# A change to a kernel

A Trainium2 kernel in raw Bass. Each change is traced through the code before it is run; then its result is given, and at the end why.

## The inputs

From the reference program:

~~~python
D_MODEL = 1024
BATCH = 1
SEQ = 1024
DEPTH = 1
DEC_BATCH = 1
DEC_SEQ = 64
PAST_LEN = 256
CHUNK = 64
MIX_WIDTH = D_MODEL
RWKV_WIDTH = MIX_WIDTH // 2
RWKV_HEAD = 64
RWKV_HEADS = RWKV_WIDTH // RWKV_HEAD
DECAY_LORA = 32
AAA_LORA = 32
GATE_LORA = 64
GLA_WIDTH = MIX_WIDTH - RWKV_WIDTH
GLA_HEADS = 4
GLA_DV = GLA_WIDTH // GLA_HEADS
GLA_DK = GLA_DV // 2
GLA_KEY_WIDTH = GLA_HEADS * GLA_DK
GLA_GATE_RANK = 16
GLA_TAU = 16.0
RWKV_PROJ = 3 * RWKV_WIDTH + DECAY_LORA + AAA_LORA + GATE_LORA
GLA_PROJ = 2 * GLA_KEY_WIDTH + GLA_WIDTH + GLA_GATE_RANK + GLA_WIDTH
IN_PROJ = RWKV_PROJ + GLA_PROJ
N_GROUPS = 4
EXPERTS_PER_GROUP = 4
N_EXPERTS = N_GROUPS * EXPERTS_PER_GROUP
TOP_K = 2
D_EXPERT = 512
RMS_EPS = 1e-6
LNX_EPS = 64e-5
kernel_name = "rwkv7_gla_hier_moe_streaming_step"
~~~

The reference program's inputs, by name, type and shape:

~~~text
x_prompt: float32 [1, 1024, 1024]
x_sample: float32 [1, 64, 1024]
c_prompt: float32 [1, 1024]
c_sample: float32 [1, 1024]
state_rwkv_shift: float32 [1, 1, 1664]
state_rwkv_wkv: float32 [1, 1, 8, 64, 64]
state_gla_kv: float32 [1, 1, 4, 64, 128]
w_ada: float32 [1, 1024, 6144]
b_ada: float32 [1, 6144]
norm1_g: float32 [1, 1024]
norm2_g: float32 [1, 1024]
w_in: float32 [1, 1024, 3216]
mu_shift: float32 [1, 1664]
w0: float32 [1, 512]
w_decay_up: float32 [1, 32, 512]
a0: float32 [1, 512]
w_a_up: float32 [1, 32, 512]
w_g_up: float32 [1, 64, 512]
k_k: float32 [1, 512]
k_a: float32 [1, 512]
r_k: float32 [1, 8, 64]
lnx_w: float32 [1, 512]
lnx_b: float32 [1, 512]
w_gla_gate_up: float32 [1, 16, 256]
b_gla_gate: float32 [1, 256]
gla_norm_g: float32 [1, 512]
w_out: float32 [1, 1024, 1024]
w_router_group: float32 [1, 1024, 4]
b_router_group: float32 [1, 4]
w_router_expert: float32 [1, 1024, 16]
b_router_expert: float32 [1, 16]
w_expert_gate: float32 [1, 16, 1024, 512]
w_expert_up: float32 [1, 16, 1024, 512]
w_expert_down: float32 [1, 16, 512, 1024]
w_ada_final: float32 [1024, 2048]
b_ada_final: float32 [2048]
normf_g: float32 [1024]
~~~

## The kernel

This version passes the check below. Parts that the changes do not touch are left out, as marked.

~~~python
from contextlib import ExitStack
import concourse.bass as bass
from concourse import mybir
F32 = mybir.dt.float32
I32 = mybir.dt.int32
U32 = mybir.dt.uint32
ALU = mybir.AluOpType
ACT = mybir.ActivationFunctionType
AX_X = mybir.AxisListType.X
P = 128
D = 1024
KT = D // P
SEQ = 1024
DEC = 64
T = SEQ + DEC
NP = SEQ // P
NT = NP + 1
# ... lines 18 to 37 left out
TAIL_AT = tail_places()
T_TAIL = NE
# ... lines 40 to 60 left out
def build(nc, a, o, debug=None):
    ctx = ExitStack()
    with ctx:
        def sem(name):
            return nc.alloc_semaphore(name=name)
# ... lines 66 to 69 left out
        d = {
            "scores": dram("block_scores", (2, 16, 4 * DIAG)),
            "inverse": dram("block_inverse", (2, 64, 256)),
            "mod": dram("mod_rows", (2, 8 * D)),
            "feat": dram("feature_major", (F_TILES * P, T)),
            "x1": dram("x_after_mixer", (T, D)),
            "h2": dram("moe_input", (T, D)),
            "y": dram("expert_rows", (NTILE * P, D)),
        }
        banks = ctx.enter_context(nc.psum_tensor("banks", [P, 8 * 512], F32))
        psum = [banks[:, 512 * i:512 * i + 512] for i in range(8)]
        c = {
            "ident": sb("ident", [P, P]), "ones": sb("ones", [P, P]), "headones": sb("headones", [P, P]),
            "after": sb("after", [P, P]),
# ... lines 84 to 96 left out
            "slots": sb("slots", [P, NT, 2], I32),
            "block_expert": sb("block_expert", [1, NBO + 1], I32),
            "share": sb("share", [P, NT, 2]),
            "shifts": sb("shifts", [P, 13, 2]),
            "by_place": sb("by_place", [P, 2, NE]),
            "strict16": sb("strict16", [P, 16, 16]),
# ... lines 103 to 108 stand in the diff
                c["xT"] = xT
                modulation_block(nc, a, d, c, psum)
                projection_block(nc, a, d, c, banks)
            recurrence_block(nc, a, o, d, c, psum)
        with nc.sbuf_tensor("final_rows", [P, 2, 3, D], F32) as final_rows:
            experts_block(nc, a, d, c, psum, final_rows)
# ... lines 115 to 123 left out
def substitution(pool, U, N, V, part, strict, ident, m, then, last):
    G_ = pool
    then(G_.tensor_tensor(N[0:m], U[0:m], strict[0:m], ALU.mult))
    then(G_.tensor_tensor(V[0:m], N[0:m], ident[0:m], ALU.add))
    for r in range(14, 0, -1):
        shape = [m, r, 15 - r]
        to = part[0:m, 0:r * (15 - r)].rearrange("p (s t) -> p s t", s=r)
        rows = V[0:m, 0:r, r + 1:16]
        then(G_.tensor_tensor(to, N[0:m, 0:r, r:r + 1].to_broadcast(shape), V[0:m, r:r + 1, r + 1:16].to_broadcast(shape), ALU.mult))
        add = G_.tensor_tensor(rows, rows, to, ALU.add)
# ... lines 134 to 136 left out
def keep_running(pe, bank, ident, count):
    for _ in range(count):
        pe.matmul(bank[:, 0:P], ident[:, :], ident[:, :], start=True, stop=True)
def over4(mask):
    return mask.unsqueeze(1).to_broadcast([mask.shape[0], 4, mask.shape[1]])
def need(eng, sem, value):
    if not isinstance(value, int) or value > 0:
        eng.wait_ge(sem, value)
def reg(eng, value):
    return value if isinstance(value, int) else eng.to_reg(value)
def modulation_block(nc, a, d, c, psum):
    with nc.cleanup_on_exit(), ExitStack() as ctx:
        def sem(name):
            return nc.alloc_semaphore(name=name)
# ... lines 151 to 155 left out
        cs = sb("cs", [2, D])
        ce = sb("ce", [2, D])
        cT = c["cT"]
        prow = sb("prow", [P, P])
        xin = sb("xin", [P, NT, D])
        sq = sb("sq", [P, D])
# ... lines 162 to 170 left out
        w_loaded = [[sem(f"w_loaded{g}{i}") for i in range(2)] for g in range(2)]
        x_loaded = [sem(f"x_loaded{n}") for n in range(NT)]
        c_loaded = sem("c_loaded")
        first_loaded = sem("first_loaded")
        b_loaded = sem("b_loaded")
        brow_zeroed = sem("brow_zeroed")
        p_loaded = sem("p_loaded")
        consts_made = sem("consts_made")
        by_place_made = sem("by_place_made")
        ident_made = sem("ident_made")
        mask_step = sem("mask_step")
        c_step = sem("c_step")
        c_turned = sem("c_turned")
        cT_ready = sem("cT_ready")
        p_turned = sem("p_turned")
        p_read = sem("p_read")
        mod_done = sem("mod_done")
        row_ready = sem("row_ready")
        row_turned = sem("row_turned")
        modT_read = sem("modT_read")
        squared = sem("squared")
        rstd_ready = sem("rstd_ready")
        log_ready = sem("log_ready")
        xn_ready = sem("xn_ready")
        x_turned = [sem(f"x_turned{i}") for i in range(2)]
        x_read = [sem(f"x_read{i}") for i in range(2)]
        scale_ready = sem("scale_ready")
        eps_made = sem("norm_eps_made")
# ... lines 199 to 206 left out
        cT_zeroed = sem("cT_zeroed")
        block = ctx.enter_context(nc.Block())
        @block.sync
        def _(sp):
# ... lines 211 to 216 left out
            for g in range(2):
                for half in range(2):
                    sp.dma_start(W[:, g, 4 * half:4 * half + 4, :], wa[:, 4 * half:4 * half + 4, 1024 * g:1024 * g + 1024]).then_inc(w_loaded[g][half], 16)
# ... lines 220 to 222 left out
        def _(pool):
# ... lines 224 to 234 left out
            nc.gpsimd.affine_select(out=c["ident"][:, :], in_=c["ones"][:, :], pattern=[[1, P]], compare_op=ALU.is_equal,
# ... lines 236 to 251 left out
            for p_ in range(NE):
                for i, v in enumerate((S_MAIN + TAILS[p_], T_TAIL * P - S_MAIN + TAIL_AT[p_])):
# ... lines 254 to 259 left out
        def _(pe):
            pe.wait_ge(ident_made, 1)
            pe.wait_ge(c_step, 4)
            for k in range(KT):
                mm = pe.transpose(psum[6][:, 2 * k:2 * k + 2], cs[:, k * P:(k + 1) * P], c["ident"][0:2, 0:2])
            mm.then_inc(c_turned, 1)
            pe.wait_ge(cT_ready, 1)
            def x_tile(n):
                m = rows_of(n)
                pe.wait_ge(xn_ready, n + 1)
                for h in range(2):
                    need(pe, x_read[h], n - 1)
                    for q in range(4):
                        mm = pe.transpose(x_b[n % 2][h][:, q * P:q * P + m], xin[0:m, n, (4 * h + q) * P:(4 * h + q + 1) * P],
                                          c["ident"][0:m, 0:m])
                    mm.then_inc(x_turned[h], 1)
            def mod_group(g):
                for q in range(KT):
                    if q % 4 == 0:
                        if g or q:
                            keep_running(pe, psum[2], c["ident"], 8)
# ... lines 281 to 285 left out
            def turn_row(g):
                pe.wait_ge(row_ready, g + 1)
                for h in range(2):
                    mm = pe.transpose(row_b[g][:, P * h:P * h + P], modrow[:, g, P * h:P * h + P], c["ident"][:, :])
# ... lines 290 to 293 left out
            pe.transpose(psum[7][:, 0:NPAR], prow[0:NPAR, :], c["ident"][0:NPAR, 0:NPAR]).then_inc(p_turned, 1)
# ... lines 295 to 301 left out
        def _(act):
# ... lines 303 to 310 left out
            def rstd_of(n):
# ... lines 312 to 316 left out
                nc.scalar.activation(rstd[0:m, n:n + 1], ss[0:m, n:n + 1], ACT.Ln, scale=1.0 / D, bias=eps[0:m, :]).then_inc(log_ready, 1)
# ... lines 318 to 335 left out
        def _(dve):
# ... lines 337 to 363 left out
            for half in range(2):
                q = slice(64 * half, 64 * half + 64)
                nc.vector.tensor_copy(c["ident64"][q, :], c["ident"][q, q]).then_inc(mask_step, 1)
# ... lines 367 to 369 left out
            for half in range(2):
                q = slice(64 * half, 64 * half + 64)
# ... lines 372 to 384 left out
def projection_block(nc, a, d, c, banks):
    with nc.cleanup_on_exit(), ExitStack() as ctx:
        sems = {}
        def sg(name):
            if name not in sems:
                sems[name] = nc.alloc_semaphore(name=name)
            return sems[name]
# ... lines 392 to 396 left out
        up = sb("up", [P, P])
# ... lines 398 to 420 left out
        X1 = slice(0, SEQ)
        X2 = slice(SEQ, T)
        H_SPANS = ((0, slice(0, 352)), (0, slice(352, SEQ)), (1, X2))
# ... lines 424 to 428 left out
        feat = d["feat"]
# ... lines 430 to 442 left out
        def mod_piece(j, u):
            if u < 2:
                at = 2 * D + D * j + 512 * u
                return w_ada, a["b_ada"], at, at
            return w_fin, b_fin, 512 * LAST_FINAL, 6 * D + 512 * LAST_FINAL
        def of_bank(first, i, rows=P):
            three = banks[0:rows, 512 * first:512 * first + 1536].rearrange("p (c t) -> p c t", c=3)
            return three[:, 0:2, 0:352] if i == 0 else three[:, 2, 0:T - 704]
        def of_row(buf, i, rows=slice(0, P), at=0):
            if i == 0:
                return buf[rows, at:at + 704].rearrange("p (c t) -> p c t", c=2)
            return buf[rows, at + 704:at + T]
# ... lines 455 to 459 left out
        def _(sp):
# ... lines 461 to 503 left out
                if j < NJ - 1:
                    up_load(j + 1)
                else:
                    mod_load(j, 2)
            for name in ("va0", "vb0", "ga0", "gb0", "va1", "q1", "k1", "ga1", "gb1", "vb1"):
# ... lines 509 to 515 stand in the diff
            sp.wait_ge(sg("ada_done"), PIECES)
            for n in "ABKRWG":
                sp.wait_ge(sg("stored_" + n), 16 * NJ)
            sp.wait_ge(sg("stored_V"), 16 * NJ)
            fetch(0, F_QD)
            store("K", F_KI + 1, NJ + 2)
            store("W", F_SG + 2, NJ + 2)
            for n in "AR":
                sp.wait_ge(sg("stored_" + n), 16 * (NJ + 2))
            for n in "BK":
                sp.wait_ge(sg("stored_" + n), 16 * (NJ + 1))
            sp.wait_ge(sg("last_K_stored"), 16)
            fetch(F_QD, F_EARLY)
            store("G", F_SG + 3, NJ + 2)
# ... lines 530 to 537 stand in the diff
            nc.gpsimd.memset(gate_up[:, :, :], 0.0).then_inc(sg("gate_up_zeroed"), 1)
            nc.gpsimd.memset(reset[:, :], 1.0).then_inc(sg("reset_filled"), 1)
            for n in "rkv":
                nc.gpsimd.memset(raw[n][:, 0:1], 0.0).then_inc(sg("reset_filled"), 1)
            pool.wait_ge(sg("reset_filled"), 4)
            nc.gpsimd.memset(tiles(reset)[:, :, 0:1], 0.0).then_inc(sg("reset_made"), 1)
# ... lines 544 to 562 left out
            def store(n, row, src, ready):
                need(pool, sg("made_" + n), ready)
                pool.dma_start(feat[bass.ds(row * P, P), :], src[:, :]).then_inc(sg("stored_" + n), 16)
# ... lines 566 to 570 left out
            def features(j):
# ... lines 572 to 577 left out
                pool.dma_start(feat[bass.ds((F_V + j) * P, P), :], mix["v"][:, :]).then_inc(sg("stored_V"), 16)
# ... lines 579 to 606 left out
        def out_of(first, i, rows=P):
            lo, hi = CHUNKS[i]
            return banks[0:rows, 512 * (first + i):512 * (first + i) + hi - lo]
        @block.tensor
        def _(pe):
            def project(dst, w):
                for i, (lo, hi) in enumerate(CHUNKS):
# ... lines 614 to 616 left out
            def raise_rank(dst, lo_row, hi_row, src):
                for i, (lo, hi) in enumerate(CHUNKS):
                    mm = pe.matmul(out_of(dst, i), up[lo_row:hi_row, :], src[lo_row:hi_row, lo:hi], start=True, stop=True)
                return mm
            def head_sums(dst, src):
                for i, (lo, hi) in enumerate(CHUNKS):
# ... lines 623 to 635 left out
            def raise_two(src):
                for i, (lo, hi) in enumerate(CHUNKS):
# ... lines 638 to 642 left out
            for i, (lo, hi) in enumerate(CHUNKS):
# ... lines 644 to 647 left out
            def diagonal(j, g):
# ... lines 649 to 652 left out
                q = slice(64 * g, 64 * g + 64)
                for u in range(2):
                    for v in range(1 + u):
                        at = slice(64 * v, 64 * v + 64) if u else slice(SEQ, T)
# ... lines 657 to 698 left out
            def gate_rank(p):
                pe.wait_ge(sg("dg_made"), 1)
                pe.wait_ge(sg("gate_up_loaded"), 128)
                for i, (lo, hi) in enumerate(CHUNKS):
# ... lines 703 to 707 left out
            for i, (lo, hi) in enumerate(CHUNKS):
# ... lines 709 to 733 left out
            keep_running(pe, mod_bank, c["ident"], 17)
        @block.scalar
        def _(act):
# ... lines 737 to 746 left out
            def take(n, src, done, index):
                need(act, sg(n + "_mixed"), done * 2)
# ... lines 749 to 852 left out
        def _(dve):
# ... lines 854 to 860 left out
            def token_mix(n, dst, mu, done, index, step):
# ... lines 862 to 867 left out
                nc.vector.scalar_tensor_tensor(dst[:, X1], df[:, X1], mu, r[:, 1:SEQ + 1], ALU.mult, ALU.add).then_inc(sg(done), 1)
                nc.vector.scalar_tensor_tensor(dst[:, X2], df[:, X2], mu, r[:, SEQ + 2:], ALU.mult, ALU.add).then_inc(sg(done), 1)
# ... lines 870 to 889 left out
            token_mix("v", kk, par[:, PC["mu"] + 12:PC["mu"] + 13], "lora_mixed", slice(12, 13), 0)
# ... lines 891 to 994 left out
def recurrence_block(nc, a, o, d, c, psum):
    with nc.cleanup_on_exit(), ExitStack() as ctx:
        sems = {}
        def sg(name):
            if name not in sems:
                sems[name] = nc.alloc_semaphore(name=name)
            return sems[name]
        def sb(name, shape, dt=F32):
            return ctx.enter_context(nc.sbuf_tensor("mixer_" + name, shape, dt))
        ident, ones, headones = c["ident"], c["ones"], c["headones"]
# ... lines 1005 to 1019 left out
        S, Ss = sb("S", [P, NJ, 64]), sb("Ss", [P, NJ, P])
# ... lines 1021 to 1023 left out
        w_out = sb("w_out", [P, KT, D])
# ... lines 1025 to 1028 left out
        rows = sb("rows", [P, 3, D])
        rows_s = sb("rows_s", [P, 3, 512])
        HALF = ((slice(0, DEC), slice(0, 512)), (slice(DEC, P), slice(512, D)))
        x, x1, h2 = [sb(n, [P, D]) for n in ("x", "x1", "h2")]
# ... lines 1033 to 1040 left out
        st = sb("st", [P, 4])
        x_all = [a["x_prompt"].rearrange("a t d -> (a t) d"), a["x_sample"].rearrange("a t d -> (a t) d")]
        feat = d["feat"].rearrange("(f p) t -> p f t", p=P)
        GATE, SCALE, SHIFT = 0, 1, 2
        block = ctx.enter_context(nc.Block())
        def w(eng, name, value):
            need(eng, sg(name), value)
# ... lines 1048 to 1059 left out
        def head(h):
            return h // 2, slice(64 * (h % 2), 64 * (h % 2) + 64)
        def halves(m):
            return [slice(0, 64), slice(64, P)][:m // 64]
        def lanes(n0):
            return slice(0, DEC if n0 == 1 else P)
# ... lines 1066 to 1077 left out
        def _(sp):
            def store(n):
                w(sp, "x1_made", 2 * (n + 1))
                sp.dma_start(d["x1"][(n - 1) * P:n * P, :], x1[:, :]).then_inc(sg("x1_stored"), 16)
                w(sp, "h2_made", n + 1)
                sp.dma_start(d["h2"][(n - 1) * P:n * P, :], h2[:, :]).then_inc(sg("h2_stored"), 16)
            def store_sample():
                w(sp, "x1_made", 2)
                for (q, cols), name in zip(HALF, ("x1_stored", "x1_half_stored")):
                    sp.dma_start(d["x1"][T - DEC:T, cols], x1[q, 0:512]).then_inc(sg(name), 16)
                w(sp, "h2_made", 1)
                for (q, cols), name in zip(HALF, ("h2_stored", "h2_half_stored")):
                    sp.dma_start(d["h2"][T - DEC:T, cols], h2[q, 0:512]).then_inc(sg(name), 16)
            def load_feats(n):
                u, cols = n % 2, slice((n - 1) * P, n * P)
                w(sp, "O_done", n - 1)
                w(sp, "Y_done", n - 1)
                for lo, hi in ((0, 20), (28, 36)):
                    sp.dma_start(feats[u][:, lo:hi, :], feat[:, lo:hi, cols]).then_inc(sg(f"feats{u}_loaded"), 16)
            def load_gates(n):
                u, cols = n % 2, slice((n - 1) * P, n * P)
                w(sp, "yg_made", n - 1)
                w(sp, "yr_made", n - 1)
                for lo, hi in ((20, 28), (36, 40)):
                    sp.dma_start(feats[u][:, lo:hi, :], feat[:, lo:hi, cols]).then_inc(sg(f"gates{u}_loaded"), 16)
# ... lines 1103 to 1118 left out
            def load_sample():
                for (q, cols), name in zip(HALF, ("x_loaded", "x_half_loaded")):
                    sp.dma_start(x[q, 0:512], x_all[1][:, cols]).then_inc(sg(name), 16)
            def second_feats(lo, hi, name):
                sp.dma_start(feats[1][:, lo:hi, :], feat[:, lo:hi, 0:P]).then_inc(sg(name), 16)
# ... lines 1124 to 1126 left out
            def row(i, at):
                sp.dma_start(rows[:, i, :], d["mod"][0:1, at * D:(at + 1) * D].to_broadcast([P, D])).then_inc(sg("rows_loaded"), 16)
                for q, cols in HALF:
                    sp.dma_start(rows_s[q, i, :], d["mod"][1:2, at * D + cols.start:at * D + cols.stop].to_broadcast([DEC, 512])).then_inc(sg("rows_loaded"), 16)
# ... lines 1131 to 1143 left out
            def third_loads():
                part_of_w_out(2)
                part_of_w_out(3)
                sp.dma_start(h2[:, :], a["norm2_g"].to_broadcast([P, D])).then_inc(sg("rows_loaded"), 16)
                for q, cols in HALF:
                    sp.dma_start(x1[q, 0:512], a["norm2_g"][:, cols].to_broadcast([DEC, 512])).then_inc(sg("rows_loaded"), 16)
                row(SCALE, 4)
                row(GATE, 2)
                row(SHIFT, 3)
# ... lines 1153 to 1157 left out
            def states_out(i, count):
                wkv_out, gla_out = ((o[3], o[4]), (o[6], o[7]))[i]
                w(sp, "wkv_turned", count)
                sp.dma_start(wkv_out.rearrange("l b h v k -> v (l b h) k"), wkv[0:64, i, :].rearrange("v (h k) -> v h k", h=8)).then_inc(sg("states_out"), 16)
                w(sp, "G_kept", count)
                g_out = gla_out.rearrange("l b (p q) k v -> q k (l b p) v", q=2)
# ... lines 1164 to 1169 stand in the diff
            load_blocks(1, P)
            load_sample()
            second_loads()
            third_loads()
            for n in range(2, NT):
                load_feats(n)
# ... lines 1176 to 1190 left out
            for name in ("x1", "h2"):
                sp.wait_ge(sg(name + "_stored"), 16 * NT + 1)
                sp.wait_ge(sg(name + "_half_stored"), 16)
        @block.tensor
        def _(pe):
            def turn(bank, src, m, n1, name):
                for j in range(src.shape[1]):
                    mm = pe.transpose(bank[0:m, j * P:(j + 1) * P], src[:, j, 0:m], ident[:, :])
# ... lines 1199 to 1206 left out
            FIRST, SECOND = slice(0, 64), slice(64, P)
# ... lines 1208 to 1212 left out
            def by_halves(bank, lhs, rhs, m, done, by=1):
# ... lines 1214 to 1216 left out
                mm.then_inc(done, by)
            def back(n0, n):
                tail = n0 == NT
# ... lines 1220 to 1222 left out
                def gvar():
                    w(pe, "O_squared", n0)
                    if tail:
# ... lines 1226 to 1228 left out
                    pe.matmul(by_four(psum[0 if tail else 7], n0), ones[:, :], ors[:, :, lanes(n0)], start=True, stop=True).then_inc(sg("gvar_done"), 1)
                def var():
                    w(pe, "yc_squared", n0)
                    if not tail:
                        w(pe, "TGV_read", n + 1)
                    pe.matmul(by_four(psum[7], n0), headones[:, :], yrs[:, :, lanes(n0)], start=True, stop=True).then_inc(sg("var_done"), 1)
                def wo(part, half, begins, ends):
                    def run():
                        if begins and tail:
                            w(pe, f"gated{half}", n0 - 1)
                            w(pe, "S_made", n0)
                        elif begins:
                            w(pe, f"TI{1 - half}_made", 2 * n + 2)
# ... lines 1242 to 1244 left out
                        for q in range(4 * part, 4 * part + 4):
                            mm = pe.matmul(psum[4 - 2 * half][:, :], yT[:, q, :], w_out[:, q, 512 * half:512 * half + 512],
                                           start=begins and q == 4 * part, stop=ends and q == 4 * part + 3)
                        if ends:
                            mm.then_inc(sg(f"wo{half}_done"), 1)
                    return run
                def ht(half):
                    def run():
                        if tail:
                            w(pe, ("gr_made", "XX1_made")[half], (n0, 3 * NT)[half])
                        elif half == 0:
# ... lines 1256 to 1262 stand in the diff
                        mm.then_inc(sg(f"ht{half}_done"), 1)
                    return run
                def rt():
                    w(pe, "ht0_read", n0)
                    w(pe, "ht1_read", n0)
# ... lines 1268 to 1272 left out
                def rt_fold():
# ... lines 1274 to 1277 left out
                def wo_sample(part):
                    def run():
# ... lines 1280 to 1283 left out
                        for q in range(4 * part, 4 * part + 4):
                            for half, cols in HALF:
                                mm = pe.matmul(psum[4][half, :], yT[:, q, 0:DEC], w_out[:, q, cols], start=q == 0, stop=q == KT - 1)
                                if q == KT - 1:
                                    mm.then_inc(sg(f"wo{half.start // DEC}_done"), 1)
                    return run
                def sum_sample():
                    w(pe, "x1_squared", n0)
                    for half, cols in HALF:
                        mm = pe.matmul(psum[4][half, 0:1], c["ident64"][:, :], st[:, 0:1], start=True, stop=True)
                    mm.then_inc(sg("x1_summed"), 1)
                def ht_sample():
                    w(pe, "ATT1_read", n + 1)
                    w(pe, "h2_made", n0)
                    for q in range(4):
                        mm = pe.transpose(psum[7][:, q * P:q * P + P], h2[:, q * P:q * P + P], ident[:, :])
                        if q >= 2:
                            mm.then_inc(sg(f"ht{q - 2}_done"), 1)
                if n0 == 1:
                    return {"mu": mu, "gvar": gvar, "var": var, "wo0a": wo_sample(0), "wo1a": wo_sample(1), "sum_sample": sum_sample, "ht0": ht_sample, "rt": rt, "rt_fold": rt_fold}
                return {"mu": mu, "gvar": gvar, "var": var, "ht0": ht(0), "ht1": ht(1), "rt": rt, "rt_fold": rt_fold,
                        "wo0a": wo(0, 0, not tail, tail), "wo1a": wo(0, 1, not tail, tail), "wo0b": wo(1, 0, tail, not tail), "wo1b": wo(1, 1, tail, not tail)}
# ... lines 1306 to 1316 left out
            def front(n, u, m, n0, n1, n2, m_next):
# ... lines 1318 to 1320 left out
                bk = back(n0, n) if n else {}
                def behind(*names):
                    for name in names:
                        if name in bk:
                            bk[name]()
# ... lines 1326 to 1388 left out
                if n == 0:
                    tb()
                    keep_running(pe, psum[5], ident, 4)
                    tv()
                    keep_running(pe, psum[5], ident, 3)
                    tgv()
                    keep_running(pe, psum[5], ident, 2)
                    tk()
                    keep_running(pe, psum[5], ident, 3)
# ... lines 1398 to 1400 left out
                    keep_running(pe, psum[5], ident, 2)
# ... lines 1402 to 1408 left out
                    keep_running(pe, psum[4], ident, 3)
                    att()
                    diagonal_scores(1, P)
                    keep_running(pe, psum[4], ident, 3)
                else:
# ... lines 1414 to 1430 left out
                    behind("wo0a")
                    rbt()
                    behind("wo1a")
# ... lines 1434 to 1452 left out
                if n == 0:
                    keep_running(pe, psum[4], ident, 3)
# ... lines 1455 to 1466 left out
                behind("ht0", "ht1")
# ... lines 1468 to 1478 left out
                if n == 0:
                    keep_running(pe, psum[4], ident, 3)
# ... lines 1481 to 1486 left out
                behind("rt")
                gla_rows((2, 3)).then_inc(sg("O_done"), 1)
                behind("rt_fold")
                if n == 0:
                    keep_running(pe, psum[4], ident, 4)
# ... lines 1492 to 1508 left out
                for h in range(8):
# ... lines 1510 to 1512 left out
                    if n == 0 and h % 4 == 0:
                        keep_running(pe, psum[4], ident, 2)
# ... lines 1515 to 1523 left out
            def turn_state(i):
                pe.wait_ge(sg("S_made"), (1, NT)[i])
                pe.wait_ge(sg("SA_read"), (1, NT)[i])
                for j in range(NJ):
                    mm = pe.transpose(psum[6][0:64, j * P:(j + 1) * P], S[:, j, :], ident[:, :])
                mm.then_inc(sg("S_turned"), 1)
            def turn_first_state():
                pe.wait_ge(sg("state_loaded"), 48)
                pe.wait_ge(sg("TGV_read"), 1)
                for j in range(NJ):
                    mm = pe.transpose(psum[7][:, j * 64:(j + 1) * 64], state_in[0:64, j * P:(j + 1) * P], ident[0:64, 0:64])
                mm.then_inc(sg("state_turned"), 1)
            diagonal_scores(0, DEC)
            steps(pe, front)
            bk = back(NT, NP)
# ... lines 1539 to 1549 stand in the diff
            pool.wait_ge(sg("earlier_counted"), 1)
            nc.gpsimd.tensor_scalar(earlier[:, :, :], earlier_i[:, :, :], 0.0, -1e-37, ALU.is_gt, ALU.mult).then_inc(sg("earlier_made"), 1)
            nc.gpsimd.memset(c["either"][:, :, :], 0.0).then_inc(sg("chosen_zeroed"), 1)
            nc.gpsimd.memset(c["before"][:, :, :], 0.0).then_inc(sg("chosen_zeroed"), 1)
            nc.gpsimd.memset(wr[:, :, :], 0.0).then_inc(sg("wr_zeroed"), 1)
            step = [0]
# ... lines 1556 to 1571 left out
            for n in range(NT):
                masks(n, P if n else DEC)
                if n == 0:
# ... lines 1575 to 1577 left out
                    nc.gpsimd.tensor_copy(fold[:, :], ident[:, 0:NG + NE]).then_inc(sg("fold_made"), 1)
                    for r in range(1, 4):
                        pool.wait_ge(sg("fold_made"), r)
                        nc.gpsimd.tensor_tensor(fold[:, :], fold[:, :], ident[:, 32 * r:32 * r + NG + NE], ALU.add).then_inc(sg("fold_made"), 1)
# ... lines 1582 to 1584 left out
        def _(act):
# ... lines 1586 to 1593 left out
            def back(n0, m):
# ... lines 1595 to 1603 left out
                def norm():
                    w(act, "x1_made", 2 * n0)
                    junk = h2T[0:m, :, :]
                    nc.scalar.activation(junk.rearrange("p a b -> p (a b)"), x1[0:m, :], ACT.Square, accum_out=st[0:m, 0:1]).then_inc(sg("x1_squared"), 1)
                    w(act, "x1_squared", n0)
                    rsqrt(st[0:m, 1:2], st[0:m, 0:1], 1.0 / D, 1, m, "x1_log", "x1_rstd", n0)
                def ht(half):
                    w(act, f"ht{half}_done", n0)
                    nc.scalar.copy(h2T[:, 4 * half:4 * half + 4, 0:m], psum[(0 if n0 == NT else 7, 1)[half]][:, :].rearrange("p (a b) -> p a b", a=4)[:, :, 0:m]).then_inc(sg(f"ht{half}_read"), 1)
                def rt():
# ... lines 1614 to 1616 left out
                def norm_sample():
                    w(act, "x1_made", 2)
                    nc.scalar.activation(h2T[:, 0:4, :].rearrange("p a b -> p (a b)"), x1[:, 0:512], ACT.Square, accum_out=st[:, 0:1]).then_inc(sg("x1_squared"), 1)
                    w(act, "x1_summed", 1)
                    rsqrt(st[:, 1:2], psum[4][:, 0:1], 1.0 / D, 1, P, "x1_log", "x1_rstd", n0)
# ... lines 1622 to 1626 left out
                return yc, gvar, var, norm, ht, norm_sample, ht_sample, rt
# ... lines 1628 to 1651 left out
            def front(n, u, m, n0, n1, n2, m_next):
                first = n == 0
                yc, gvar, var, norm, ht, norm_sample, ht_sample, rt = back(n0, P)
# ... lines 1655 to 1710 left out
                first or rt()
# ... lines 1712 to 1728 left out
            yc, _, var, norm, ht, _, _, rt = back(NT, P)
# ... lines 1730 to 1735 left out
            rt()
        @block.vector
        def _(dve):
# ... lines 1739 to 1742 left out
            def constants():
                dve.wait_ge(sg("rows_loaded"), 192)
                nc.vector.scalar_tensor_tensor(rows[:, SCALE, :], rows[:, SCALE, :], 1.0, h2[:, :], ALU.add, ALU.mult).then_inc(sg("rows_made"), 1)
                nc.vector.scalar_tensor_tensor(rows_s[:, SCALE, :], rows_s[:, SCALE, :], 1.0, x1[:, 0:512], ALU.add, ALU.mult).then_inc(sg("rows_made"), 1)
# ... lines 1747 to 1752 left out
            def back(n, u, m, n0):
# ... lines 1754 to 1772 left out
                def add(half):
                    cols = slice(512 * half, 512 * half + 512)
                    w(dve, f"wo{half}_done", n0)
# ... lines 1776 to 1778 left out
                    nc.vector.tensor_tensor(x1[0:m, cols], psum[4 - 2 * half][0:m, :], rows[0:m, GATE, cols], ALU.mult).then_inc(sg(f"gated{half}"), 1)
                    w(dve, f"gated{half}", n0)
                    w(dve, "x_loaded", 16 * n)
                    nc.vector.tensor_tensor(x1[0:m, cols], x1[0:m, cols], x[0:m, cols], ALU.add).then_inc(sg("x1_made"), 1)
                def norm():
                    w(dve, "x1_rstd", n0)
                    w(dve, "h2_stored", 16 * (n - 1) + 1)
# ... lines 1786 to 1794 stand in the diff
                    nc.vector.tensor_tensor(x1[:, 0:512], psum[4][:, :], rows_s[:, GATE, :], ALU.mult).then_inc(sg("gated0"), 1)
                    w(dve, "gated0", n0)
                    w(dve, "x_loaded", 16)
                    w(dve, "x_half_loaded", 16)
                    nc.vector.tensor_tensor(x1[:, 0:512], x1[:, 0:512], x[:, 0:512], ALU.add).then_inc(sg("x1_made"), 2)
                def norm_sample():
                    w(dve, "x1_rstd", n0)
                    nc.vector.scalar_tensor_tensor(h2[:, 0:512], x1[:, 0:512], st[:, 1:2], rows_s[:, SCALE, :], ALU.mult, ALU.mult).then_inc(sg("h2_scaled"), 1)
                    w(dve, "h2_scaled", n0)
                    nc.vector.tensor_tensor(h2[:, 0:512], h2[:, 0:512], rows_s[:, SHIFT, :], ALU.add).then_inc(sg("h2_made"), 1)
                def rt():
# ... lines 1806 to 1808 left out
                return mu, yg, yr, add, norm, rt, add_sample, norm_sample
            def front(n, u, m, n0, n1, n2, m_next):
                first = n == 0
                mu, yg, yr, add, norm, rt, add_sample, norm_sample = back(n, u, DEC if n == 1 else P, n0)
                at = bass.ds(tile_of(n), 1)
                def scaled_states():
# ... lines 1815 to 1817 left out
                    for v in range(2):
                        q = slice(64 * v, 64 * v + 64)
# ... lines 1820 to 1825 left out
                    for v in range(2):
                        q = slice(64 * v, 64 * v + 64)
# ... lines 1828 to 1903 left out
                for v in range(2):
                    q = slice(64 * v, 64 * v + 64)
# ... lines 1906 to 1910 left out
                if not first:
                    rt()
# ... lines 1913 to 1919 left out
                for v in range(2):
                    q = slice(64 * v, 64 * v + 64)
# ... lines 1922 to 1933 left out
            def select(n0):
                m = DEC if n0 == 1 else P
                row = c["logits"][0:m, tile_of(n0 - 1), :]
                w(dve, "rt_read", n0)
                dve.wait_ge(sg("earlier_made"), 1)
                places(row[:, 0:NG], placed[0:m, :], m)
                then(V.tensor_scalar(group[0:m, :], placed[0:m, :], 0.0, None, ALU.is_equal))
                then(V.tensor_tensor(of_group[0:m], row[:, NG:].rearrange("p (g e) -> p g e", g=NG), group[0:m, :].unsqueeze(2).to_broadcast([m, NG, EG]), ALU.mult))
                then(V.tensor_reduce(out=row[:, R_LE:R_LE + EG], in_=of_group[0:m].rearrange("p g e -> p e g"), axis=AX_X, op=ALU.add))
                V.tensor_copy(row[:, R_GROUP:R_GROUP + NG], group[0:m, :]).then_inc(sg("group_kept"), 1)
                places(row[:, R_LE:R_LE + EG], row[:, R_PLACE:R_PLACE + EG], m)
                then(V.tensor_scalar(top2[0:m, :], row[:, R_PLACE:R_PLACE + EG], 1.5, None, ALU.is_lt))
# ... lines 1946 to 1955 left out
            mu, yg, yr, add, norm, rt = back(NT, 1, P, NT)[0:6]
# ... lines 1957 to 1963 left out
            rt()
# ... lines 1965 to 1968 left out
def experts_block(nc, a, d, c, psum, final_rows):
    with nc.cleanup_on_exit(), ExitStack() as ctx:
        sems = {}
        def sg(name):
            if name not in sems:
                sems[name] = nc.alloc_semaphore(name="moe_" + name)
            return sems[name]
        def sb(name, shape, dt=F32):
            return ctx.enter_context(nc.sbuf_tensor("moe_" + name, shape, dt))
        ident, ones, after, logits, share = c["ident"], c["ones"], c["after"], c["logits"], c["share"]
# ... lines 1979 to 1984 left out
        either, before = c["either"], c["before"]
# ... lines 1986 to 1999 left out
        order_f, order = sb("order_f", [1, NE]), sb("order", [1, NE], I32)
# ... lines 2001 to 2011 left out
        wd = sb("wd", [P, 2, DE // P, D])
        xg, xgo = sb("xg", [P, 2, D]), sb("xgo", [P, D])
# ... lines 2014 to 2021 left out
        yrow, ytail, yo = sb("yrow", [P, 2, D]), sb("ytail", [P, 2, 512]), sb("yo", [P, 2, 512])
# ... lines 2023 to 2028 left out
        up = a["w_expert_up"].rearrange("l e (k p) n -> p (l e) k n", p=P)
        down = a["w_expert_down"].rearrange("l e (k p) n -> p (l e) k n", p=P)
        TILES = []
        for p_ in range(NE):
            if tail_of(p_) and TAIL_AT[p_] % P == 0:
                TILES.append(("tail", TAIL_AT[p_] // P))
            TILES.append(("main", p_))
        def tail_tile(g):
            return TILES.index(("tail", g))
# ... lines 2038 to 2049 left out
        def w(eng, name, value):
            need(eng, sg(name), value)
# ... lines 2052 to 2059 left out
        def _(sp):
# ... lines 2061 to 2067 left out
            def tail_out(p):
# ... lines 2069 to 2072 left out
                cols = 8 * by
                row = T_TAIL * P + TAIL_AT[p]
                for g in range(P // by):
                    sp.dma_start(d["y"][row:row + n, cols * g:cols * (g + 1)],
                                 ytail[by * g:by * g + n, p % 2, 0:cols]).then_inc(sg(f"ytail{p % 2}_stored"), 16)
# ... lines 2078 to 2082 left out
            for p in range(NE):
# ... lines 2084 to 2087 left out
                if p == 5:
# ... lines 2089 to 2094 left out
                    for r in range(2):
                        for i, at in enumerate((5, 7, 6)):
                            sp.dma_start(final_rows[:, r, i, :], d["mod"][r:r + 1, at * D:(at + 1) * D].to_broadcast([P, D])).then_inc(sg("rows_loaded"), 16)
                    sp.dma_start(xgo[:, :], a["normf_g"].rearrange("(l n) -> l n", l=1).to_broadcast([P, D])).then_inc(sg("rows_loaded"), 16)
# ... lines 2099 to 2105 left out
            for u in range(2):
                sp.wait_ge(sg(f"ytail{u}_stored"), 16 * STORES[u])
            sp.sem_inc(sg("tails_out"), 1)
        @block.gpsimd
        def _(pool):
# ... lines 2111 to 2121 left out
            def take(i):
# ... lines 2123 to 2125 left out
                pool.indirect_dma_start(out=xg[:, i % 2, :], out_offset=None, in_=d["h2"],
                                        in_offset=bass.IndirectOffsetOnAxis(ap=plan_token[:, col:col + 1], axis=0)).then_inc(sg(f"x{i % 2}_loaded"), 16)
            def tail(p):
# ... lines 2129 to 2155 left out
        def _(pe):
# ... lines 2157 to 2228 left out
            def over_pass(k):
# ... lines 2230 to 2240 left out
                for u in range(2):
                    for h in range(2):
                        w(pe, f"turn{h}_read", now)
                    for name, wt, bank, done, read, reado in (("gate", wg, psum[2 * u], "gate_done", "sil_made", "silo_made"),
# ... lines 2245 to 2252 left out
                        mm.then_inc(sg(done), 1)
# ... lines 2254 to 2281 left out
        def _(act):
# ... lines 2283 to 2298 left out
            def expert(p):
# ... lines 2300 to 2319 left out
                act.dma_start(d["y"][p * P:(p + 1) * P, :], yrow[:, u, :]).then_inc(sg(f"y{u}_stored"), 16)
# ... lines 2321 to 2355 left out
            for u in range(2):
                act.wait_ge(sg(f"y{u}_stored"), 16 * NE // 2)
# ... lines 2358 to 2361 left out
        def _(dve):
            done = [0]
            def then(op):
                done[0] += 1
                op.then_inc(sg("route_step"), 1)
                dve.wait_ge(sg("route_step"), done[0])
# ... lines 2368 to 2514 left out
def combine_block(nc, a, o, d, c, rows, banks):
    with nc.cleanup_on_exit(), ExitStack() as ctx:
        sems = {}
        def sg(name):
            if name not in sems:
                sems[name] = nc.alloc_semaphore(name="final_" + name)
            return sems[name]
# ... lines 2522 to 2525 left out
        st = sb("st", [P, NT, 2])
        eps = sb("eps", [P, 1])
        shifts_T = sb("shifts_T", [13, 2, P])
        slots, share, ident = c["slots"], c["share"], c["ident"]
        GATE, SCALE, SHIFT = 0, 1, 2
# ... lines 2531 to 2537 left out
        def w(eng, name, value):
            need(eng, sg(name), value)
        @block.sync
        def _(sp):
            for n, m in TILES:
                sp.wait_ge(sg(f"y{max(n - 2, 0)}_loaded"), 32)
                sp.dma_start(x[0:m, n, :], d["x1"][n * P:n * P + m, :]).then_inc(sg(f"x{n}_loaded"), 16)
# ... lines 2545 to 2558 left out
        def _(pool):
# ... lines 2560 to 2564 left out
            for i, n in enumerate(POOLED):
                pool.wait_ge(sg("out_scaled"), n + 1)
                w(pool, "shifted", i)
                nc.gpsimd.tensor_tensor(y1[:, n, :], y1[:, n, :], rows[:, 0, SHIFT, :], ALU.add).then_inc(sg("shifted"), 1)
# ... lines 2569 to 2585 left out
        def _(act):
# ... lines 2587 to 2589 left out
            for n, m in TILES:
                for i in range(2):
                    nc.scalar.activation(diag[:, n, i, :], ident[:, :], ACT.Copy, scale=share[:, n, i:i + 1]).then_inc(sg("diag_made"), 1)
            act.wait_ge(sg("eps_made"), 1)
            for n, m in TILES:
                act.wait_ge(sg("x2_made"), n + 1)
                nc.scalar.activation(y2[0:m, n, :], pair(n)[0:m, :], ACT.Square, accum_out=st[0:m, n, 0:1]).then_inc(sg("squared"), 1)
                act.wait_ge(sg("squared"), n + 1)
                nc.scalar.activation(st[0:m, n, 1:2], st[0:m, n, 0:1], ACT.Ln, scale=1.0 / D, bias=eps[0:m, :]).then_inc(sg("log_made"), 1)
                act.wait_ge(sg("log_made"), n + 1)
                nc.scalar.activation(st[0:m, n, 1:2], st[0:m, n, 1:2], ACT.Exp, scale=-0.5).then_inc(sg("rstd_made"), 1)
        @block.vector
        def _(dve):
            V = nc.vector
            def head(n, m):
                r = 0 if m == P else 1
                dve.wait_ge(sg("y_summed"), n + 1)
                V.tensor_tensor(pair(n)[0:m, :], pair(n)[0:m, :], rows[0:m, r, GATE, :], ALU.mult).then_inc(sg("y_gated"), 1)
# ... lines 2608 to 2610 left out
            def tail(n, m):
                r = 0 if m == P else 1
                dve.wait_ge(sg("rstd_made"), n + 1)
                V.scalar_tensor_tensor(y1[0:m, n, :], pair(n)[0:m, :], st[0:m, n, 1:2], rows[0:m, r, SCALE, :], ALU.mult, ALU.mult).then_inc(sg("out_scaled"), 1)
# ... lines 2615 to 2617 left out
                V.tensor_tensor(y1[0:m, n, :], y1[0:m, n, :], rows[0:m, r, SHIFT, :], ALU.add).then_inc(sg("out_made"), 1)
# ... lines 2619 to 2643 left out
~~~

## The check

Each version is built for the chip and then run in the instruction-level simulator with its race detector on. The run must end, and the outputs must be finite and agree with the reference within bounds. A version can fail by a data race, a semaphore race, a deadlock, NaN or inf, wrong values, a read of memory that it has not written, or a refusal by the build. The simulator fills memory that was never written with NaN and refuses most reads of bytes that still belong to an earlier tile.

## Change 1, to the kernel above

~~~diff
--- before.py
+++ after.py
@@ -103,6 +103,7 @@
             "ident16": sb("ident16", [P, 16, 16]),
             "quarter": sb("quarter", [P, 4]),
         }
+        c["features_stored"] = sem("features_stored")
         with nc.sbuf_tensor("feats0", [P, F_TILES, P], F32) as feats0:
             c["feats0"] = feats0
             with nc.sbuf_tensor("xT", [P, KT, T], F32) as xT:
@@ -509,7 +510,8 @@
                 gla_load(name)
             def store(n, row, ready):
                 sp.wait_ge(sg("made_" + n), ready)
-                sp.dma_start(feat[row * P:row * P + P, :], out[n][:, :]).then_inc(sg(f"last_{n}_stored"), 16)
+                done = sg(f"last_{n}_stored") if n in "KW" else c["features_stored"]
+                sp.dma_start(feat[row * P:row * P + P, :], out[n][:, :]).then_inc(done, 16)
             def fetch(lo, hi):
                 sample = feat.rearrange("(f p) t -> p f t", p=P)[:, lo:hi, SEQ:T]
                 sp.dma_start(c["feats0"][:, lo:hi, 0:DEC], sample).then_inc(sg("first_fetched"), 16)
@@ -530,8 +532,7 @@
             store("B", F_GV + 3, NJ + 2)
             for n in "WG":
                 sp.wait_ge(sg("stored_" + n), 16 * (NJ + 1))
-            for n in "WGB":
-                sp.wait_ge(sg(f"last_{n}_stored"), 16)
+            sp.wait_ge(sg("last_W_stored"), 16)
             sp.wait_ge(sg("first_fetched"), 32)
         @block.gpsimd
         def _(pool):
@@ -1164,6 +1165,7 @@
                 for q in range(2):
                     sp.dma_start(g_out[q], gkeep[64 * q:64 * q + 64, i, :, :]).then_inc(sg("states_out"), 16)
             load_blocks(0, DEC)
+            sp.wait_ge(c["features_stored"], 32)
             sp.dma_start(feats[0][:, F_EARLY:F_TILES, 0:DEC], feat[:, F_EARLY:F_TILES, SEQ:T]).then_inc(sg("feats0_loaded"), 16)
             state_loads()
             first_loads()
@@ -1256,7 +1258,10 @@
                             w(pe, "ATT1_read", n + 1)
                         else:
                             w(pe, "XX1_made", 3 * n + 3)
-                        w(pe, "h2_made", n0)
+                        if tail and half == 0:
+                            w(pe, "h2_first_made", 1)
+                        else:
+                            w(pe, "h2_made", n0)
                         b_ = psum[(0 if tail else 7, 1)[half]]
                         for q in range(4):
                             mm = pe.transpose(b_[:, q * P:(q + 1) * P], h2[:, (4 * half + q) * P:(4 * half + q + 1) * P], ident[:, :])
@@ -1539,11 +1544,15 @@
             for name in ("wo0b", "mu", "wo1b", "var"):
                 bk[name]()
             turn_state(1)
-            for name in ("wo0a", "wo1a", "ht0", "ht1", "rt", "rt_fold"):
+            for name in ("wo0a", "wo1a"):
+                bk[name]()
+            keep_running(pe, psum[5], ident, 20)
+            for name in ("ht0", "ht1", "rt", "rt_fold"):
                 bk[name]()
         @block.gpsimd
         def _(pool):
             nc.gpsimd.memset(XX[:, 1:3, :, :, :], 0.0).then_inc(sg("XX_zeroed"), 1)
+            pool.wait_ge(c["features_stored"], 32)
             nc.gpsimd.memset(eps[:, 0:1], LNX_EPS).then_inc(sg("eps_made"), 1)
             nc.gpsimd.memset(eps[:, 1:2], RMS_EPS).then_inc(sg("eps_made"), 1)
             nc.gpsimd.iota(earlier_i[:, :, :], [[1, 4], [-1, 4]], base=0, channel_multiplier=0).then_inc(sg("earlier_counted"), 1)
@@ -1786,9 +1795,11 @@
                     if n == 2:
                         w(dve, "h2_half_stored", 16)
                     w(dve, "ht1_done", n0 - 1)
-                    nc.vector.scalar_tensor_tensor(h2[0:m, :], x1[0:m, :], st[0:m, 1:2], rows[0:m, SCALE, :], ALU.mult, ALU.mult).then_inc(sg("h2_scaled"), 1)
-                    w(dve, "h2_scaled", n0)
-                    nc.vector.tensor_tensor(h2[0:m, :], h2[0:m, :], rows[0:m, SHIFT, :], ALU.add).then_inc(sg("h2_made"), 1)
+                    parts_of = [(slice(0, D), "h2_made")] if n0 < NT else [(slice(0, 512), "h2_first_made"), (slice(512, D), "h2_made")]
+                    for i, (cols, made) in enumerate(parts_of):
+                        nc.vector.scalar_tensor_tensor(h2[0:m, cols], x1[0:m, cols], st[0:m, 1:2], rows[0:m, SCALE, cols], ALU.mult, ALU.mult).then_inc(sg("h2_scaled"), 1)
+                        w(dve, "h2_scaled", n0 + i)
+                        nc.vector.tensor_tensor(h2[0:m, cols], h2[0:m, cols], rows[0:m, SHIFT, cols], ALU.add).then_inc(sg(made), 1)
                 def add_sample():
                     for half in range(2):
                         w(dve, f"wo{half}_done", n0)
~~~

### Trace

1. Hunks in order.
 - Build: a new semaphore `c["features_stored"]`, allocated in the outer scope.
 - Projection `store`: the last stores of K and W keep `last_K_stored` and `last_W_stored`; any other name increments `features_stored`.
 - Projection end: the waits on `last_G_stored` and `last_B_stored` go; the one on `last_W_stored` stays.
 - Recurrence sync: a wait for 32 after `load_blocks(0, DEC)`, before the read of `feat[:, F_EARLY:F_TILES, SEQ:T]`.
 - `ht`: the tail's half 0 waits `h2_first_made` 1 instead of `h2_made`.
 - PE tail: 20 filler matmuls into `psum[5]`, columns 0 to 127, between `wo1a` and `ht0`.
 - Pool: a wait for 32 after the `XX` memset.
 - DVE `norm`: at n0 = NT the two operations on `h2` become four, over columns 0:512 and 512:1024.

2. Does 32 count exactly the right stores? The printed calls of the sync `store` are K, W, G and B. G is `store("G", F_SG + 3, NJ + 2)` and B is `store("B", F_GV + 3, NJ + 2)`. Each non-KW call adds 16, so the total is 32. A partial sum cannot reach 32, so the wait passes only when both DMAs have fully completed. The removed waits named W, G and B, and K is waited for earlier by `sp.wait_ge(sg("last_K_stored"), 16)`, so no other last store is orphaned. Pool's `stored_` semaphores are a separate set.

3. Does the semaphore survive the projection's `cleanup_on_exit`? It is not in that block's `sems` dict; it is created by `c["features_stored"] = sem(...)` before the block opens. Nothing printed clears it, and both waiters only read it. Three places use the key: the store, the sync wait and the Pool wait. All run after its creation.

4. Are the DRAM rows ordered? G and B write whole rows of `feat`, including the sample columns. In recurrence the first printed sync read of `feat` is `feat[:, F_EARLY:F_TILES, SEQ:T]`, after the wait. `load_feats`, `load_gates` and `second_feats` read `feat` too, and the printed calls come after it on the same sequencer; a wait there holds back their issue. `load_blocks` stands in lines left out; its name and the DRAM list suggest scores and inverse, but that is not printed.

5. The stores also read SBUF: `out["G"]` and `out["B"]` belong to the projection's scope, and recurrence tensors can be placed on those bytes while the DMAs still read. What writes early? On Pool, `memset(XX[:, 1:3, ...])` precedes the new wait and everything after it, `eps`, `earlier_i` and `wr` included, follows it. On sync, `load_blocks(0, DEC)` precedes it and the state, `x` and `w_out` loads follow it. ACT and DVE have no printed wait on `features_stored`; ACT's first writes in `front(0)` follow PE work on feats0, of which rows up to `F_EARLY` were already fetched under `first_fetched` 32. Whether those early writes land on `out` depends on allocation sizes and on lines left out. No printed line shows an overlap, and none shows there is none. This stays an open risk. feats0 itself sits in an outer scope and does not move.

6. The DVE split at n0 = NT, by hand. Earlier tiles and the sample each add one to `h2_scaled`, giving NT-1 = 8. i = 0: the scale of columns 0:512 makes it 9, the wait is for `n0 + 0` = 9, and the add increments `h2_first_made` to 1. i = 1: the scale of 512:1024 makes it 10, the wait is for 10, and the add raises `h2_made` from 8 to 9 = NT. For n0 below NT there is one part, slice 0:1024, and i = 0, so counts are as before. Each wait meets exactly one set of increments. The waits on `h2_stored` and `ht1_done` stay ahead of both parts, so both overwrites of old `h2` are covered. Operands remain fp32 SBUF slices with the [P, 1] scalar `st`.

7. PE at the tail. `ht(0)` reads columns (0 + q)*128 for q 0 to 3, which is 0:512, exactly the first part, after `h2_first_made` 1. `ht(1)` reads 512:1024 after `h2_made` 9. No transpose reads a half before its add. The `gr_made` and `XX1_made` waits for banks 0 and 1 are kept.

8. Does the store of the last `h2` tile still see both halves? `store(n)` waits `h2_made` n + 1 = 9 and reads all of `h2`, while the first add now increments another semaphore. Between the first add and the one raising `h2_made`, DVE runs the second scale and then waits for its completion through `h2_scaled` 10. The Trainium skill states VectorE's queue is strict FIFO and that a held operation starts only after the pipe of the one before empties (one that is not held starts earlier), though it warns that this does not make data visible to an immediately following operation. Here a whole operation plus a semaphore wait intervenes. The first half has landed before the second add starts. The call for the last store may be in left-out lines; the count is the same.

9. The filler in `psum[5]`. Who could still be reading that bank? The printed tail banks are 4 and 2 (`wo`), 0 and 1 (`ht`), 7 (`var`), 0 (`gvar`) and 6 (`turn_state`). Before the filler, PE has passed `S_made` NT, `SA_read` NT and, in `var`, `yc_squared` NT, so late readers of scores, state and `mu` would mostly be done. The last writer and reader of bank 5 are in lines left out. The filler starts and stops its own group, and `rt`, which follows it on PE, cannot lose an open accumulation printed here: `wo0a` and `wo1a` close theirs in banks 4 and 2.

10. Deadlock? `h2_first_made` is raised by DVE without needing `ht0`. Sync's wait for 32 depends only on DMAs already issued, and so does Pool's. No cycle.

11. Weighing. No certain fault is found. The riskiest new access is the in-flight read of `out["G"]` and `out["B"]` past the block's end; the two waits for 32 close it for Pool's later work and the later sync loads, while `XX`, `load_blocks` and early DVE writes rest on placement. Bank 5 comes second. If either failed, a data race would be met first. The counts agree throughout, so the forecast is a pass.

Verdict before the run: it passes the check (chance of passing: 68 in 100).

### Result

The version passed the check. It also gave the right result on a Trainium2 chip.

## Why change 1 passed

A near version failed with a data race:

~~~text
RaceCondition: Single-core race (core 0)
READ(feature_major) without proper synchronization with prior op WRITE(feature_major) that updates features_stored to 16, but this READ only waited on features_stored >= 0. Both are SDMA packets (numbered per (queue, engine) ring, over the whole run, in the order their producers registered them): prior is packets on HWDGE queue of SP (qSPDynamicHW) engines 0,1,2,3,4,5,6,7,8,9,10,11,12,13,14,15 (#111 on engine 0); current is packets on HWDGE queue of SP (qSPDynamicHW) engines 0,1,2,3,4,5,6,7,8,9,10,11,12,13,14,15 (#114 on engine 0): same ring (engine 0), but no packet from #111 up to (not inclu [cut]
[cut]
~~~

From that version to this one:

~~~diff
--- before.py
+++ after.py
@@ -1166,4 +1166,5 @@
                     sp.dma_start(g_out[q], gkeep[64 * q:64 * q + 64, i, :, :]).then_inc(sg("states_out"), 16)
             load_blocks(0, DEC)
+            sp.wait_ge(c["features_stored"], 32)
             sp.dma_start(feats[0][:, F_EARLY:F_TILES, 0:DEC], feat[:, F_EARLY:F_TILES, SEQ:T]).then_inc(sg("feats0_loaded"), 16)
             state_loads()
~~~

The easiest place to break is the sample read at the head of the recurrence's sync stream. The projection now leaves its block without waiting for the G and B stores: the waits on `last_G_stored` and `last_B_stored` are gone, and what remains after the B store are the waits on Pool's `stored_W` and `stored_G`, on `last_W_stored` and on `first_fetched`, none of which covers the last G and B stores. Both stores write whole rows of `feat`, sample columns included, and `feat[:, F_EARLY:F_TILES, SEQ:T]` reads sample columns.

`sp.wait_ge(c["features_stored"], 32)` before that DMA keeps it right. Two stores of 16 each make 32, so the wait passes only when both have landed.

The near version differs by that line alone. Its message reports a READ of `feature_major` that "only waited on features_stored >= 0" after a WRITE "that updates features_stored to 16", the first of the two stores, likely G. Both are on SP's HWDGE queue, on all 16 engines, and the message even notes "same ring (engine 0)".

The deciding rule is on the DMA skill page and the message agrees with it: issue order on one queue or ring does not order a later DMA's read after an earlier DMA's write; only the full completion count does. Pool's own wait for 32 did not order the sync engine's read.

The trace in hindsight. The forecast was right. Steps 2 and 4 decided it: 16 + 16 = 32, and the wait stands before the printed sample read. Step 11, though, ranked the SBUF reuse of `out` as the riskiest access and did not name the `feat` read that the near version's race shows.



Step 4 left `load_blocks` to left-out lines; step 5 left early ACT and DVE writes to placement, and step 9 left bank 5's last user to left-out lines. The clean simulator run with the race detector settles these for this build in the simulator; the separate chip result was right, which does not prove an absence of races there.

To carry over. When completion waits for DRAM stores move from the end of one block into the next, check that the engine issuing the first dependent DMA read itself waits for the full count of all those stores, since sharing a DMA queue does not order them.
